# A change to a kernel

A Trainium2 kernel in raw Bass. Each change is traced through the code before it is run; then its result is given, and at the end why.

## The inputs

From the reference program:

~~~python
D_MODEL = 1024
BATCH = 1
SEQ = 512
DEPTH = 2
N_MIXERS = 2
RWKV_HEAD_SIZE = 64
RWKV_HEADS = D_MODEL // RWKV_HEAD_SIZE
DECAY_LORA = 64
AAA_LORA = 64
GATE_LORA = 160
GN_EPS = 64e-5
N_SHIFT_BRANCHES = 6
POOL_WINDOWS = (2, 4, 8, 16)
POOL_GROUPS = 4
POOL_GROUP_WIDTH = D_MODEL // POOL_GROUPS
PEER_HEADS = 8
N_KEYS = 128
N_EXPERTS = N_KEYS * N_KEYS
PEER_TOPK = 16
PEER_DK = 256
PEER_DK_HALF = PEER_DK // 2
PEER_BLOCK = 128
ALPHA = (2 * DEPTH) ** 0.25
BETA = (8 * DEPTH) ** -0.25
LN_EPS = 1e-5
N_MOD = 6
kernel_name = 'hybrid_rwkv7_pool_peer_deepnorm_adaln'
_drawn_inputs = setup_inputs
def setup_inputs(seed: int = 0) -> dict:
    key = jax.random.key(seed)
    ks = list(jax.random.split(key, 32))
    D = D_MODEL
    n_rwkv = (DEPTH + 1) // 2
    n_pool = DEPTH // 2
    H, N = RWKV_HEADS, RWKV_HEAD_SIZE
    return {
        'x': _normal(ks[0], (BATCH, SEQ, D), 1.0),
        'c': _normal(ks[1], (BATCH, D), 1.0),
        'ada_w': _normal(ks[2], (DEPTH, D, N_MOD * D), D ** -0.5),
        'ada_b': _normal(ks[3], (DEPTH, N_MOD * D), 0.02),
        'ln_g': 1.0 + _normal(ks[4], (DEPTH, 2, D), 0.05),
        'ln_b': _normal(ks[5], (DEPTH, 2, D), 0.02),
        'rw_mu': jax.random.uniform(ks[6], (n_rwkv, N_SHIFT_BRANCHES, D), jnp.float32),
        'rw_w_rkv': _normal(ks[7], (n_rwkv, 3, D, D), D ** -0.5),
        'rw_w0': jax.random.uniform(ks[8], (n_rwkv, D), jnp.float32, -6.0, -1.0),
        'rw_w1': _normal(ks[9], (n_rwkv, D, DECAY_LORA), 0.5 * D ** -0.5),
        'rw_w2': _normal(ks[10], (n_rwkv, DECAY_LORA, D), 0.5 * DECAY_LORA ** -0.5),
        'rw_a0': _normal(ks[11], (n_rwkv, D), 0.1),
        'rw_a1': _normal(ks[12], (n_rwkv, D, AAA_LORA), D ** -0.5),
        'rw_a2': _normal(ks[13], (n_rwkv, AAA_LORA, D), AAA_LORA ** -0.5),
        'rw_g1': _normal(ks[14], (n_rwkv, D, GATE_LORA), D ** -0.5),
        'rw_g2': _normal(ks[15], (n_rwkv, GATE_LORA, D), GATE_LORA ** -0.5),
        'rw_k_k': 0.85 + _normal(ks[16], (n_rwkv, D), 0.05),
        'rw_k_a': 1.0 + _normal(ks[17], (n_rwkv, D), 0.05),
        'rw_r_k': _normal(ks[18], (n_rwkv, H, N), 0.1),
        'rw_lnx_g': 1.0 + _normal(ks[19], (n_rwkv, D), 0.05),
        'rw_lnx_b': _normal(ks[20], (n_rwkv, D), 0.02),
        'rw_w_o': _normal(ks[21], (n_rwkv, D, D), BETA * D ** -0.5),
        'pl_w_in': _normal(ks[22], (n_pool, D, D), D ** -0.5),
        'pl_w_grp': _normal(ks[23], (n_pool, POOL_GROUPS, POOL_GROUP_WIDTH, POOL_GROUP_WIDTH), POOL_GROUP_WIDTH ** -0.5),
        'pl_scale': 1.0 + _normal(ks[24], (n_pool, D), 0.1),
        'pl_w_out': _normal(ks[25], (n_pool, D, D), BETA * D ** -0.5),
        'pe_w_q': _normal(ks[26], (DEPTH, D, PEER_HEADS * PEER_DK), D ** -0.5),
        'pe_keys': _normal(ks[27], (DEPTH, PEER_HEADS, 2, N_KEYS, PEER_DK_HALF), PEER_DK_HALF ** -0.5),
        'pe_u': _normal(ks[28], (DEPTH, N_EXPERTS, D), D ** -0.5),
        'pe_v': _normal(ks[29], (DEPTH, N_EXPERTS, D), BETA),
    }
def setup_inputs(seed=0):
    import zlib
    import numpy as np
    out = dict(_drawn_inputs(seed))
    spreads = {}
    factors = {'rw_w1': 2.95, 'rw_w2': 3.056, 'rw_a0': 3.197, 'rw_lnx_g': 3.126, 'rw_lnx_b': 4.54}
    for name, (base, spread) in spreads.items():
        noise = np.random.default_rng([zlib.crc32(name.encode()), seed]).standard_normal(out[name].shape)
        drawn = base * np.exp(spread * noise) if base else spread * noise
        out[name] = __import__('jax').numpy.asarray(drawn.astype(out[name].dtype))
    for name, factor in factors.items():
        out[name] = (out[name] * factor).astype(out[name].dtype)
    return out
~~~

## The kernel

This version passes the check below. Parts that the changes do not touch are left out, as marked.

~~~python
from contextlib import ExitStack
import concourse.bass as bass
from concourse import mybir
# ... lines 4 to 9 stand in the diff
P = 128
HEAD = 64
TOPK = 16
POOL_WINDOWS = (2, 4, 8, 16)
DEPTH = 2
# ... lines 15 to 17 left out
N_MOD = 6
# ... lines 19 to 21 left out
    def __init__(self, eng, sem, per=0):
        self.eng, self.sem, self.per, self.base, self.n, self.turn = eng, sem, per, 0, 0, None
# ... lines 24 to 26 left out
    def send(self, ins):
        ins.then_inc(self.sem, 1)
        self.n += 1
    def wait(self):
        if self.turn is None:
            self.eng.wait_ge(self.sem, self.base + self.n)
        else:
            self.eng.wait_ge(self.sem, self.turn * self.per + (self.base + self.n))
    def enter(self, turn, first=0):
# ... lines 36 to 41 left out
def signals(nc, ctx, prefix, made, last):
    def sem(name):
        made.append(nc.alloc_semaphore(prefix + name))
        return made[-1]
# ... lines 46 to 54 left out
    def __call__(self, name, shape, dtype=F32):
# ... lines 56 to 64 left out
FIRST_MODS = 2
BESIDE_PRODUCTS = DEPTH * N_MOD - FIRST_MODS
# ... lines 67 to 69 left out
HALF_P = P // 2
def scan_views(held):
    at, views = 0, {}
# ... lines 73 to 77 left out
def turn_x(pe, const, x_sb, banks, x_loaded, x_turned, h_made):
    TT, KT = x_sb.shape[1], x_sb.shape[2] // P
# ... lines 80 to 87 left out
def modulate(nc, dve, const, layer, which, banks, hT, at, x_turned, h_made):
    KT, S = hT.shape[1], 512
# ... lines 90 to 95 left out
def phase_rwkv_products(nc, made, const, arena, rw, xT, p, cols_in, const_in, heads_in, scan_in, ada, mod_rows):
    with ExitStack() as ctx:
        sem = signals(nc, ctx, "rwp_", made, False)
        KT, S = xT.shape[1], xT.shape[2]
        D = KT * P
        TT = S // P
        HALF = D // 2
        DL, AL, GL = p["w1"].shape[1], p["a1"].shape[1], p["g1"].shape[1]
        GR = GL - P
        NH = D // HEAD
        modT, ones = const["modT"], const["ones"]
# ... lines 107 to 109 left out
        xs = arena("xs", [P, 2, KT, S])
# ... lines 111 to 113 left out
        tw, ta, tg = arena("tw", [DL + 1, S]), arena("ta", [P, S]), arena("tg", [P, 2, S])
        sq, sig, mu1 = arena("sq", [P, 2, S]), arena("sig", [P, KT]), arena("mu1", [P, 48])
        mod_acc, to_sum, bias1 = arena("mod_acc", [P, D]), arena("to_sum", [P, KT, NH]), arena("bias1", [P, 2 * KT])
        held = rw["held"]
        w1 = held[:, 0:KT * DL].rearrange("p (k e) -> p k e", e=DL)
        a1 = held[:, KT * DL:KT * (DL + AL)].rearrange("p (k e) -> p k e", e=AL)
        g1 = held[:, KT * (DL + AL):KT * (DL + AL + GL)].rearrange("p (k e) -> p k e", e=GL)
        NF = 4
        first_w = [rw[n][:].rearrange("p k s -> p (k s)")[:, 2 * D * b:2 * D * b + 2 * D].rearrange("p (m k q) -> p m k q", m=2, q=P)
                   for n in ("kT", "aT") for b in range(2)]
        first_acc = [sq[:, b, 0:2 * P].rearrange("p (m q) -> p m q", q=P) for b in range(2)]
# ... lines 125 to 133 stand in the diff
        first_sums = [b[:, 0:2 * KT].rearrange("p (m k) -> p m k", k=KT) for b in (mod_bank, norm_bank)]
# ... lines 135 to 137 left out
        first_loaded = [sem(f"first{n}_loaded") for n in range(NF)]
        first_step, first_summed = sem("first_step"), sem("first_summed")
# ... lines 140 to 145 stand in the diff
        part_made, xs_made, product_done, evacuated = sem("part_made"), sem("xs_made"), sem("product_done"), sem("evacuated")
# ... lines 147 to 152 left out
        TG = S0 + 2 * TT
        GA = TG + 2
        TA = GA + TT
        GB = TA + 1
# ... lines 157 to 159 left out
        slot_of = {0: 0, 1: 1, 2: 0, 3: 1, 5: 1, 4: 0}
# ... lines 161 to 167 left out
        def w_at(n, k):
            at = KT * n + k
# ... lines 170 to 172 left out
        def _(sp):
# ... lines 174 to 177 left out
                    sp.dma_start(first_w[k % NF][:, m].rearrange("p k q -> p (k q)"), ada[m, k]).then_inc(first_loaded[k % NF], 16)
# ... lines 179 to 184 stand in the diff
            for k in range(KT):
# ... lines 186 to 194 left out
            sp.wait_ge(product_done, K0)
            for k in range(MORE, KT):
# ... lines 197 to 209 stand in the diff
            sp.dma_start(mod_rows.rearrange("(m p) -> m p", p=P), raw_rows).then_inc(rows_stored, 16)
# ... lines 211 to 214 left out
        def _(pool):
# ... lines 216 to 223 left out
        def _(dve):
# ... lines 225 to 289 left out
            for i, n in enumerate(xs_order):
# ... lines 291 to 302 left out
                for _ in range(mods_after.get(n, 0) * KT):
                    add_mod(mods)
# ... lines 305 to 311 stand in the diff
            dve.wait_ge(raw_made, 1)
            ch(v.tensor_copy(modT[:, two:], raw[:, two:]))
            for layer in range(DEPTH):
                for n in (1, 4):
                    m = layer * N_MOD + n
                    if m >= FIRST_MODS:
                        of_m = modT[:, m * KT:(m + 1) * KT]
                        ch(v.tensor_scalar(of_m, of_m, 1.0, None, ALU.add))
            dve.wait_ge(raw_turned, 1)
            v.tensor_copy(raw_rows, mod_bank[0:modT.shape[1], 0:P]).then_inc(rows_made, 1)
# ... lines 322 to 334 stand in the diff
                if k >= 2:
# ... lines 336 to 339 left out
            def room(n):
                if n >= RING:
                    pe.wait_ge(evacuated, n - RING + 1)
                return ring[n % RING]
            def product(width, terms):
                n = count[0]
                out = room(n)[0:width, :]
                for j, (lhsT, rhs) in enumerate(terms):
                    mm = pe.matmul(out, lhsT, rhs, start=(j == 0), stop=(j == len(terms) - 1))
                mm.then_inc(product_done, 1)
                count[0] += 1
# ... lines 351 to 405 left out
            product(DL, [(w1[:, k], xs[:, slot_of[3], k]) for k in range(KT)])
            sum_mod(7)
# ... lines 408 to 414 stand in the diff
                for t in range(TT):
                    product(P, [(tw[:, t * P:(t + 1) * P], w2[:, half * HALF:(half + 1) * HALF])])
# ... lines 417 to 442 stand in the diff
                product(P, [(a2[:, m * P:(m + 1) * P], ta[:])])
            assert count[0] == END
        @block.scalar
        def _(act):
            def take(n, out, func, width=P, bias=0.0):
                act.wait_ge(product_done, n + 1)
                nc.scalar.activation(out, ring[n % RING][0:width, :], func, bias=bias).then_inc(evacuated, 1)
            def take_v(j):
# ... lines 451 to 456 stand in the diff
            act.wait_ge(cols_loaded, 16)
# ... lines 458 to 474 stand in the diff
            nc.scalar.activation(rw["n16"][:], rw["n16"][:], ACT.Sqrt).then_inc(norm_root, 1)
            for half in range(2):
# ... lines 477 to 488 stand in the diff
    return cols.unsqueeze(2).to_broadcast([P, cols.shape[1], n])
def phase_rwkv_scan(nc, made, const, arena, rw, p, D, S, w_o, w_out):
    with ExitStack() as ctx:
        sem = signals(nc, ctx, "scan_", made, True)
        KT, TT = D // P, S // P
        NH = D // HEAD
        RH = NH // 2
        RT = RH * HEAD // P
        STREAMS, SH = 2, RH // 2
# ... lines 498 to 502 left out
        cols, ident = const["cols"], const["ident"]
# ... lines 504 to 546 left out
        q_done, q_taken, u_done, u_taken = sem("q"), sem("q_taken"), sem("u"), sem("u_taken")
# ... lines 548 to 594 left out
                    ins = g.tensor_scalar(factor[:, m], rw["aT"][:, n, c * P:(c + 1) * P], c_ka[:, n:n + 1], omka[:, n:n + 1],
                                          ALU.mult, ALU.add)
# ... lines 597 to 638 left out
                ch(v.tensor_tensor(t1[:], t0[:], chunk("aT", K), ALU.mult))
# ... lines 640 to 1009 left out
    D = ln_g.shape[0]
    g0 = (layer * N_MOD + 3 * which + 2) * D
    for name, row in (("gate", mod_rows[g0:g0 + D]), ("g_row", ln_g), ("b_row", ln_b)):
# ... lines 1013 to 1019 left out
    v, D = nc.vector, nt["square"].shape[1]
# ... lines 1021 to 1024 left out
    ch(v.scalar_tensor_tensor(out=t, in0=x, scalar=ALPHA, in1=t, op0=ALU.mult, op1=ALU.add, accum_out=total))
    v.tensor_scalar(nt["mean"][:, i:i + 1], total, -1.0 / D, None, ALU.mult).then_inc(nt["mean_made"], 1)
def norm_dev(nc, act, nt, i, t):
    a, D = nc.scalar, nt["square"].shape[1]
# ... lines 1029 to 1039 left out
    ch(v.scalar_tensor_tensor(out=t, in0=t, scalar=mean, in1=g_row[:], op0=ALU.add, op1=ALU.mult))
# ... lines 1041 to 1045 left out
        sem = signals(nc, ctx, "out0_", made, False)
        xt, gate, g_row, b_row = kept["x"], kept["gate"], kept["g_row"], kept["b_row"]
        TT, D = xt.shape[1], xt.shape[2]
        KT, S = D // P, TT * P
# ... lines 1050 to 1118 left out
def phase_pool_mixer(nc, made, const, arena, base, kept, w_in, load_norm, p):
    with ExitStack() as ctx:
        sem = signals(nc, ctx, "pool_", made, False)
        xt, gate, g_row, b_row = kept["x"], kept["gate"], kept["g_row"], kept["b_row"]
        TT, D = xt.shape[1], xt.shape[2]
        KT, S = D // P, TT * P
# ... lines 1125 to 1128 left out
        arena = Arena(nc, "pool", w_in["end"], arena.end)
# ... lines 1130 to 1142 left out
        ring, xb, cb = [ps[:, b] for b in range(KT)], [ps[:, 4], ps[:, 5]], ps[:, 6]
# ... lines 1144 to 1149 left out
        product_done, z_made, p_made = sem("product"), sem("z_made"), sem("p_made")
# ... lines 1151 to 1258 left out
        def _(dve):
# ... lines 1260 to 1315 left out
            for t in range(TT):
                dve.wait_ge(y_done, t + 1)
                norm_sum(nc, ch, nt, t, of_tile[t % 2], xt[:, t], gate)
                norm_out(nc, dve, ch, nt, t, of_tile[t % 2], xt[:, t], g_row, b_row)
HEAD_TILES = 7
BETWEEN_TILES = 8
# ... lines 1322 to 1334 stand in the diff
EXP_AT, TURN_AT = 4, 2
WITH_NORM = 3
FETCH_LAG = 3
def phase_peer(nc, made, const, arena, kept, pe_t, name, layer, w_q, keysT, uT, u_rows, v_tab, v_rows, mod_rows, w_dram, gelu_dram,
               load_norm, dst, w_next=None):
    with ExitStack() as ctx:
        sem = signals(nc, ctx, name + "_", made, True)
        x_sb = kept["x"]
        TT, D = x_sb.shape[1], x_sb.shape[2]
        KT, S = D // P, TT * P
        DT, GT = TT - 1, TT - 1
        SD = DT * P
        HEADS = w_q.shape[0]
        SLOTS = HEADS * TOPK
        ET = uT.shape[0]
        G = 4
        GROUPS = P // G
        A_TILE = GROUPS // BLOCK_TILES
        AT_BETWEEN = HEADS * HEAD_TILES
# ... lines 1354 to 1356 left out
        HALF, HALF_TILES, PIECES = GROUPS // 2, BLOCK_TILES // 2, 4
        assert LAST_TILES >= NU + HALF_TILES and GROUPS % BLOCK_TILES == 0
# ... lines 1359 to 1368 stand in the diff
        def dots_by(e):
            if e < AT_BETWEEN:
                n, r = divmod(e, HEAD_TILES)
                if n < 2:
# ... lines 1373 to 1392 stand in the diff
            return min(EARLY_ROWS + e + 1, SLOTS)
# ... lines 1394 to 1407 stand in the diff
        nt = norm_tiles(ending, sem, D, TT)
# ... lines 1409 to 1413 left out
        early = Arena(nc, arena.prefix + "a", shared, arena.end)
        over = Arena(nc, arena.prefix + "aover", shared, arena.end)
# ... lines 1416 to 1426 stand in the diff
        slots = early("slots", [P, 3, TT, SLOTS])
        idx_f = early("idx_f", [P, 2, TOPK])
        h_rows = [kept["gate"], kept["g_row"]]
# ... lines 1430 to 1439 left out
        pf = [kept[n][:, 0:SD] for n in ("gate", "g_row", "b_row")]
        assert len(pf) == NH
        acc = ctx.enter_context(nc.psum_tensor(f"{name}_acc", [P, TT, D], F32))
# ... lines 1443 to 1449 stand in the diff
        w_loaded = [sem("w0_loaded"), sem("w1_loaded")]
        q_done, q_taken, s_done, s_taken = sem("q_done"), sem("q_taken"), sem("s_done"), sem("s_taken")
        less_made, all_less, exp_made, slots_made = sem("less"), sem("all_less"), sem("exp"), sem("slots")
        slots_turned, slotT_made = sem("slots_turned"), sem("slotT")
# ... lines 1454 to 1468 left out
        h_rows_loaded, idx_made, dot_done, dots_gelu = sem("h_rows_loaded"), sem("idx"), sem("dot_done"), sem("dots_gelu")
        row_loaded = [sem(f"row{q}_loaded") for q in range(NG)]
        acc_made = sem("acc_made")
        h_copied, h_own_made, idx_moved, dots_moved = sem("h_copied"), sem("h_own"), sem("idx_moved"), sem("dots_moved")
        own_gelu, own_made, own_turned, own_taken, gated = sem("own_gelu"), sem("own"), sem("own_turned"), sem("own_taken"), sem("gated")
        with nc.Block() as block:
            @block.sync
            def _(sp):
# ... lines 1477 to 1504 left out
                def move_idx(n):
                    sp.wait_ge(idx_made, n + 1)
                    for c in range(COPIES):
                        at = n * TOPK + c * HEAD_OWN
                        sp.dma_start(idx_own[copies[c], n * HEAD_OWN:(n + 1) * HEAD_OWN],
                                     idx[own, 0, at:at + HEAD_OWN]).then_inc(idx_moved, 16)
                for n in range(2):
                    load_head(n)
# ... lines 1513 to 1519 stand in the diff
                for e in range(ET):
# ... lines 1521 to 1527 left out
                    if e == AT_BLOCKS + MOVE_AT:
                        sp.wait_ge(dot_done, MIXED)
                        to = dots_turned[own].rearrange("t (n c i) -> t n c i", c=COPIES, i=HEAD_OWN)
# ... lines 1531 to 1565 left out
            def _(pe):
                turn_x(pe, const, x_sb, ub, None, x_turned, h_made)
                pe.wait_ge(h_made, KT)
                def query(n):
                    pe.wait_ge(w_loaded[n % 2], 32 * (n // 2) + 32)
                    if n > 0:
                        pe.wait_ge(wlo_made, 2 * n)
# ... lines 1573 to 1579 stand in the diff
                            else:
                                pe.matmul(qb[s], whi[:, n % 2, k, cs], hhi[:, k], start=(k == 0), stop=False)
                                pe.matmul(qb[s], whi[:, n % 2, k, cs], hlo[:, k], start=False, stop=False)
                                mm = pe.matmul(qb[s], wlo[:, n % 2, k, cs], hhi[:, k], start=False, stop=(k == KT - 1))
                        mm.then_inc(q_done, 1)
# ... lines 1585 to 1592 stand in the diff
# ... lines 1593 to 1610 left out
                for e in range(ET):
# ... lines 1612 to 1617 left out
# ... lines 1618 to 1625 stand in the diff
                        pe.matmul(four[2][:, 0:OWN], dots_turned[own], const["ident"][own, own], start=True, stop=True).then_inc(own_turned, 1)
# ... lines 1627 to 1664 left out
            def _(act):
# ... lines 1666 to 1726 left out
                for q in range(NH):
                    act.wait_ge(u_loaded[q], 16)
                    a.activation(uhi[:, q], u[:, q], ACT.Copy).then_inc(uhi_made, 1)
                for e in range(ET):
                    n, r = divmod(e, HEAD_TILES)
                    if n < HEADS and r == 0:
                        take_query(n)
# ... lines 1734 to 1740 stand in the diff
                        gate_group(0)
                        gate_group(1)
                    if e == AT_BLOCKS + OWN_GELU_AT:
                        act.wait_ge(dots_moved, 16 * COPIES)
                        a.activation(dots_turned[own], dots_turned[own], ACT.Gelu).then_inc(own_gelu, 1)
# ... lines 1746 to 1782 left out
            def _(pool):
# ... lines 1784 to 1839 left out
                if w_next is not None:
                    for k in range(IN_EARLY):
                        pool.wait_ge(next_rounded, k + 1)
                        g.tensor_tensor(next_lo[:, k], next_raw[:, k], next_hi[:, k].bitcast(F32), ALU.subtract).then_inc(next_split, 1)
            @block.vector
            def _(dve):
                v = nc.vector
                ch = Chain(dve, s_dve)
# ... lines 1848 to 1861 stand in the diff
                    dve.wait_ge(row_loaded[at % NG], 16 * (at // NG + 1))
                    if s == 0:
                        v.tensor_scalar(acc_g, row[:, at % NG], p_g[:, 0:1], None, ALU.mult).then_inc(acc_made, 1)
# ... lines 1865 to 1868 left out
                n_dots, n_rows, may_dot = [0], 0, [0]
                def fill():
                    if n_dots[0] < may_dot[0]:
                        dot(n_dots[0])
                        n_dots[0] += 1
# ... lines 1874 to 1878 left out
                def top16(values, rest, out, index):
                    lists = range(len(values))
                    together([v.max(out[n][:, 0:8], values[n]) for n in lists])
                    together([v.match_replace(rest[n], out[n][:, 0:8], values[n], LOWEST) for n in lists] +
                             [v.max_index(index[n][:, 0:8], out[n][:, 0:8], values[n]) for n in lists])
                    together([v.max(out[n][:, 8:16], rest[n]) for n in lists])
                    together([v.max_index(index[n][:, 8:16], out[n][:, 8:16], rest[n]) for n in lists])
                for n in range(HEADS):
                    for s in range(2):
                        dve.wait_ge(s_taken, 2 * n + (s + 1))
                        if s == 1 or n > 1:
# ... lines 1890 to 1914 stand in the diff
                    v.tensor_scalar(idx[:, :, col], idx_f[:], float(layer * ET * P), None, ALU.add).then_inc(idx_made, 1)
# ... lines 1916 to 1921 stand in the diff
                v.tensor_tensor(heads, heads, spread(total[:], TOPK), ALU.mult).then_inc(slots_made, 1)
# ... lines 1923 to 1931 stand in the diff
                for n in range(DT * GROUPS):
# ... lines 1933 to 1935 left out
                    v.tensor_tensor(pair[n % 2], iota_p.unsqueeze(1).unsqueeze(1).to_broadcast([P, 2, G, P]),
                                    slotT[:, 1:3, n * G:(n + 1) * G].unsqueeze(3).to_broadcast([P, 2, G, P]), ALU.is_equal).then_inc(j_made, 1)
# ... lines 1938 to 1994 left out
def hybrid_trunk(nc, x, xT, ada, ln_g, ln_b, cols_in, const_in, heads_in, scan_in, rw_w_rkv, rw_w0, rw_w1, rw_w2, rw_a1, rw_a2,
# ... lines 1996 to 1998 left out
    S, D = x.shape
    KT, TT = D // P, S // P
# ... lines 2001 to 2007 left out
    const = dict(made=made, ident=made[:, 0:P], ones=made[:, P:2 * P], iota=made[:, 2 * P:3 * P],
                 cols=fixed("cols", [P, COLS]), cond=fixed("cond", [P, KT]),
                 **{n: fixed(n, [P, DEPTH * N_MOD * KT]) for n in ("modT", "mod_raw")})
# ... lines 2011 to 2013 left out
    first, second, third = [], [], []
    rwa = area("rw")
    rw = {n: rwa(n, [P, KT, S]) for n in ("rT", "kT", "aT")}
    rw.update({n: rwa(n, [P, TT, D]) for n in ("s", "v", "g")})
    rw.update(n16=rwa("n16", [D // HEAD, S]), held=rwa("held", [P, 2304]))
# ... lines 2019 to 2025 left out
    kept = dict(x=keep("x", [P, TT, D]), **{n: keep(n, [P, D]) for n in ("gate", "g_row", "b_row")})
# ... lines 2027 to 2032 left out
    def peer(layer, dst, w_next=None):
# ... lines 2034 to 2045 left out
    half, j = p % HALF_P, np.arange(HALF_P)[None, :]
    one = lambda x: np.broadcast_to(x, np.broadcast_shapes(x.shape, (P, 1))).astype(np.float32)
    heads = np.concatenate([one(np.arange(16)[None, :] == 2 * m + p // HEAD) for m in range(8)], 1)
# ... lines 2049 to 2065 left out
    first = made["ada"][:FIRST_MODS].reshape(FIRST_MODS, -1, P, x.shape[1] // P, P).transpose(0, 3, 2, 1, 4)
# ... lines 2067 to 2070 left out
    L, D, _ = w_q.shape
# ... lines 2072 to 2092 left out
~~~

## The check

Each version is built for the chip and then run in the instruction-level simulator with its race detector on. The run must end, and the outputs must be finite and agree with the reference within bounds. A version can fail by a data race, a semaphore race, a deadlock, NaN or inf, wrong values, a read of memory that it has not written, or a refusal by the build. The simulator fills memory that was never written with NaN and refuses most reads of bytes that still belong to an earlier tile.

## Change 1, to the kernel above

~~~diff
--- before.py
+++ after.py
@@ -4,6 +4,7 @@
 F32 = mybir.dt.float32
 F32R = mybir.dt.float32r
 U32 = mybir.dt.uint32
+BF16 = mybir.dt.bfloat16
 ALU = mybir.AluOpType
 ACT = mybir.ActivationFunctionType
 AX = mybir.AxisListType
@@ -125,9 +126,14 @@
         NG, NV = TT, 5 * KT
         mod_w = [rw[n][:, t] for n in ("g", "v") for t in range(NG)]
         NM = len(mod_w)
-        mod_sum = [mod_acc[:], rw["aT"][:].rearrange("p k s -> p (k s)")[:, 0:D]]
+        beside = rw["aT"][:].rearrange("p k s -> p (k s)")
+        mod_sum = [mod_acc[:], beside[:, 0:D]]
+        QUARTER = D // 4
+        mod_out = [beside[:, D + QUARTER * b:D + QUARTER * (b + 1)] for b in range(2)]
+        mod_row = beside[0:BESIDE_PRODUCTS * KT, D + 2 * QUARTER:D + 2 * QUARTER + P]
         raw_rows = sq[0:modT.shape[1], 0, 0:P]
-        w2, a2, g2a, g2b = w[0][0:DL + 1, :], w[1], w[2], w[3][0:GR, :]
+        w2, a2, g2a, g2b = w[0][0:DL + 1, :], w[1], w[2], w[3]
+        quarter = [slice(GR * q, GR * (q + 1)) for q in range(P // GR)]
         RING = 6
         ps = ctx.enter_context(nc.psum_tensor("rwp_ps", [P, 8, 512], F32))
         ring, mod_bank, norm_bank = [ps[:, b] for b in range(RING)], ps[:, 6], ps[:, 7]
@@ -140,6 +146,7 @@
         raw_taken, shifts_made = sem("raw_taken"), sem("shifts")
         mod_loaded = [sem(f"mod{n}_loaded") for n in range(NM)]
         mod_used, mod_summed, raw_made = sem("mod_used"), sem("mod_summed"), sem("raw_made")
+        mod_taken, mod_gathered, mod_turned = sem("mod_taken"), [sem(f"mod_gathered{b}") for b in range(2)], sem("mod_turned")
         raw_turned, rows_made, rows_stored = sem("raw_turned"), sem("rows_made"), sem("rows_stored")
         h_made, pad_made, row_made = sem("h_made"), sem("pad_made"), sem("row_made")
         w_loaded, lora_loaded, low_loaded = [sem(f"w{n}_loaded") for n in range(OWN + MORE)], sem("lora_loaded"), sem("low_loaded")
@@ -179,6 +186,13 @@
             def load_w(n, k):
                 slot, _ = w_at(n, k)
                 sp.dma_start(w[slot], p["w_rkv"][n][k * P:(k + 1) * P, :]).then_inc(w_loaded[slot], 16)
+            def gather_mod(n):
+                sp.wait_ge(mod_taken, n + 1)
+                if n >= 2:
+                    sp.wait_ge(mod_gathered[n % 2], 32 * (n // 2))
+                for c in range(2):
+                    sp.dma_start(mod_row[n * KT + c:n * KT + c + KT - 1:2],
+                                 mod_out[n % 2][0:P:GR, c * P:(c + 1) * P]).then_inc(mod_gathered[n % 2], 16)
             sp.dma_start(cols[:], cols_in).then_inc(cols_loaded, 16)
             load_first(0)
             sp.dma_start(const["made"][:], const_in).then_inc(const_loaded, 16)
@@ -197,13 +211,17 @@
                 load_w(1, k)
             for k in range(KT - MORE):
                 load_w(2, k)
+            for n in range(3):
+                gather_mod(n)
             sp.wait_ge(product_done, V0)
             for k in range(KT - MORE, KT):
                 load_w(2, k)
             sp.dma_start(w2[0:DL], p["w2"]).then_inc(low_loaded, 16)
             sp.dma_start(w2[DL:DL + 1], p["w0"].rearrange("(a d) -> a d", a=1)).then_inc(low_loaded, 16)
-            for dst, s in ((a2[0:AL, :], p["a2"]), (g2a, p["g2"][0:P, :]), (g2b, p["g2"][P:GL, :])):
+            for dst, s in ((a2[0:AL, :], p["a2"]), (g2a, p["g2"][0:P, :]), *((g2b[q], p["g2"][P:GL, :]) for q in quarter)):
                 sp.dma_start(dst, s).then_inc(low_loaded, 16)
+            for n in range(3, BESIDE_PRODUCTS):
+                gather_mod(n)
             sp.wait_ge(product_done, TA + 1)
             sp.dma_start(held[:, 0:scan_in.shape[1]], scan_in).then_inc(held_loaded, 16)
             sp.wait_ge(rows_made, 1)
@@ -305,7 +323,7 @@
                     mods += 1
             dve.wait_ge(norm_root, 1)
             ch(v.reciprocal(n16[:], n16[:]))
-            dve.wait_ge(mod_summed, BESIDE_PRODUCTS)
+            dve.wait_ge(mod_turned, 1)
             two = FIRST_MODS * KT
             ch(v.tensor_copy(raw[:, two:], mod_bank[:, 0:BESIDE_PRODUCTS * KT]))
             v.tensor_tensor(raw[:], raw[:], biasT, ALU.add).then_inc(raw_made, 1)
@@ -322,13 +340,13 @@
         @block.tensor
         def _(pe):
             count = [0]
-            def sum_column(n, k):
-                return pe.matmul(mod_bank[:, n * KT + k:n * KT + k + 1], mod_sum[n % 2][:, k * P:(k + 1) * P], ones[:, 0:1],
-                                 start=True, stop=True)
             def sum_mod(n):
                 pe.wait_ge(mod_used, KT * (n + 1))
-                for k in range(KT):
-                    mm = sum_column(n, k)
+                if n >= 1:
+                    pe.wait_ge(mod_taken, n)
+                for q in range(4):
+                    mm = pe.matmul(mod_bank[quarter[q], QUARTER * (n % 2):QUARTER * (n % 2 + 1)], ones[:, 0:GR],
+                                   mod_sum[n % 2][:, QUARTER * q:QUARTER * (q + 1)], start=True, stop=True, skip_group_check=True)
                 mm.then_inc(mod_summed, 1)
             def sum_first(k):
                 pe.wait_ge(first_step, KT * (k + 1))
@@ -408,7 +426,7 @@
             rest(2, 6)
             rest(2, 7)
             assert count[0] == S0
-            pe.wait_ge(low_loaded, 16 * 5)
+            pe.wait_ge(low_loaded, 16 * 8)
             pe.wait_ge(row_made, 1)
             pe.wait_ge(evacuated, TW + 1)
             for half in range(2):
@@ -417,26 +435,36 @@
             pe.wait_ge(xs_made, 5 * KT)
             product(P, [(g1[:, k, 0:P], xs[:, slot_of[5], k]) for k in range(KT)])
             sum_mod(8)
-            product(GR, [(g1[:, k, P:GL], xs[:, slot_of[5], k]) for k in range(KT)])
+            out = room(TG + 1)
+            for k in range(KT):
+                for q in quarter:
+                    mm = pe.matmul(out[q], g1[:, k, P:GL], xs[:, slot_of[5], k], start=(k == 0), stop=(k == KT - 1),
+                                   skip_group_check=True)
+            mm.then_inc(product_done, 1)
+            count[0] += 1
             def gates(half):
+                cs, at = slice(half * HALF, (half + 1) * HALF), (GA, GB)[half]
                 for t in range(TT):
-                    cs = slice(half * HALF, (half + 1) * HALF)
-                    product(P, [(tg[:, 0, t * P:(t + 1) * P], g2a[:, cs]), (tg[0:GR, 1, t * P:(t + 1) * P], g2b[:, cs])])
+                    pe.matmul(room(at + t), tg[:, 0, t * P:(t + 1) * P], g2a[:, cs], start=True, stop=False, skip_group_check=True)
+                for t in range(TT):
+                    pe.matmul(ring[(at + t) % RING], tg[quarter[t], 1, t * P:(t + 1) * P], g2b[quarter[t], cs], start=False, stop=True,
+                              skip_group_check=True).then_inc(product_done, 1)
+                count[0] += TT
             pe.wait_ge(evacuated, TG + 2)
             gates(0)
             pe.wait_ge(xs_made, 6 * KT)
-            pe.wait_ge(mod_used, KT * 10)
-            for k in range(KT):
-                mm = pe.matmul(room(TA)[0:AL, :] if k == 0 else ring[TA % RING][0:AL, :], a1[:, k], xs[:, slot_of[4], k],
-                               start=(k == 0), stop=(k == KT - 1), skip_group_check=True)
-                last = sum_column(9, k)
-            mm.then_inc(product_done, 1)
-            count[0] += 1
-            last.then_inc(mod_summed, 1)
+            sum_mod(9)
+            product(AL, [(a1[:, k], xs[:, slot_of[4], k]) for k in range(KT)])
             gates(1)
             pe.wait_ge(evacuated, TA + 1)
             pe.wait_ge(ta_padded, 1)
             for m in range(KT):
+                if m == 0:
+                    for b in range(2):
+                        pe.wait_ge(mod_gathered[b], 16 * BESIDE_PRODUCTS)
+                    rows_in = BESIDE_PRODUCTS * KT
+                    pe.wait_ge(mod_taken, BESIDE_PRODUCTS)
+                    pe.transpose(mod_bank[:, 0:rows_in], mod_row, const["ident"][0:rows_in, 0:rows_in]).then_inc(mod_turned, 1)
                 if m == KT // 2:
                     pe.wait_ge(raw_made, 1)
                     pe.transpose(mod_bank[0:modT.shape[1], 0:P], raw[:], const["ident"][:]).then_inc(raw_turned, 1)
@@ -451,6 +479,12 @@
                 half, t = divmod(j, TT)
                 n = V0 + j if j < RING else V6 + j - RING
                 take(n, rw["v"][:, t, half * HALF:(half + 1) * HALF], ACT.Copy)
+            def take_mod(n):
+                act.wait_ge(mod_summed, n + 1)
+                if n >= 2:
+                    act.wait_ge(mod_gathered[n % 2], 32 * (n // 2))
+                nc.scalar.activation(mod_out[n % 2], mod_bank[:, QUARTER * (n % 2):QUARTER * (n % 2 + 1)],
+                                     ACT.Copy).then_inc(mod_taken, 1)
             def take_gates(half):
                 for t in range(TT):
                     take((GA, GB)[half] + t, rw["g"][:, t, half * HALF:(half + 1) * HALF], ACT.Copy)
@@ -458,17 +492,25 @@
             nc.scalar.activation(sig[:], cols[:, AT_COND:AT_BIAS], ACT.Sigmoid).then_inc(sig_made, 1)
             for m in range(KT):
                 take(R0 + m, rw["rT"][:, m], ACT.Copy)
+            take_mod(0)
+            take_mod(1)
             for m in range(KT):
+                if m == KT - 1:
+                    take_mod(2)
                 act.wait_ge(product_done, K0 + m + 1)
                 if m >= 2:
                     act.wait_ge(norm_step, m - 1)
                 nc.scalar.activation(sq[:, m % 2], ring[(K0 + m) % RING], ACT.Square,
                                      scale=cols[:, 64 + m:65 + m]).then_inc(sq_made, 1)
                 take(K0 + m, rw["kT"][:, m], ACT.Copy)
+            take_mod(3)
             act.wait_ge(mod_used, NV)
+            for n in range(4, 7):
+                take_mod(n)
             for j in range(RING):
                 take_v(j)
             take(TW, tw[0:DL], ACT.Tanh, DL)
+            take_mod(7)
             for j in range(RING, KT):
                 take_v(j)
             act.wait_ge(norm_max, 1)
@@ -477,12 +519,14 @@
                 for t in range(TT):
                     take(S0 + half * TT + t, rw["s"][:, t, half * HALF:(half + 1) * HALF], ACT.Sigmoid)
             take(TG, tg[:, 0], ACT.Sigmoid)
-            take(TG + 1, tg[0:GR, 1], ACT.Sigmoid, GR)
+            take_mod(8)
+            take(TG + 1, tg[:, 1], ACT.Sigmoid)
+            take_mod(9)
             act.wait_ge(mod_used, BESIDE_PRODUCTS * KT)
             take_gates(0)
             take(TA, ta[0:AL], ACT.Copy, AL)
             take_gates(1)
-            act.wait_ge(mod_summed, BESIDE_PRODUCTS)
+            act.wait_ge(mod_turned, 1)
             for m in range(KT):
                 take(A0 + m, rw["aT"][:, m], ACT.Sigmoid, bias=cols[:, 56 + m:57 + m])
 def spread(cols, n):
@@ -1322,13 +1366,16 @@
 BLOCK_TILES = 16
 NU, NH, NL = 6, 3, 4
 TURN = 12
-NG = 7
+NG = 8
 OWN = 32
 COPIES = 4
 FIRST_DOTS = 8
-HEAD_DOTS = 8
-BETWEEN_DOTS = 3
-LAST_DOTS = 16
+HEAD_DOTS = 12
+BETWEEN_DOTS = 8
+BEFORE_EXP = 5
+LAST_DOTS = 8
+FULL_ROWS = 4
+CAND = FULL_ROWS * TOPK + (TOPK - FULL_ROWS) * FULL_ROWS
 EARLY_ROWS = 8
 ACT_GATES = 3
 MOVE_AT, OWN_GELU_AT, OWN_TURN_AT, DOTS_END = 14, 16, 20, 8
@@ -1359,10 +1406,10 @@
         UD = SD - OWN
         OT, OWN_SLOTS, HEAD_OWN = DT - 1, SLOTS // COPIES, TOPK // COPIES
         DOTS = SLOTS + OWN_SLOTS
-        MIXED = FIRST_DOTS + 2 * OWN_SLOTS
+        MIXED = FIRST_DOTS + (HEADS - 2) * HEAD_DOTS + BETWEEN_DOTS
         own = slice(P - OWN, P)
         copies = [slice(OWN * c, OWN * (c + 1)) for c in range(COPIES)]
-        AT_DOTS = FIRST_DOTS + (HEADS - 2) * HEAD_DOTS + BETWEEN_DOTS
+        AT_DOTS = MIXED
         IN_BLOCKS = DOTS - LAST_DOTS - AT_DOTS
         V_TURNS = (ET - NU - 2) // TURN
         assert V_TURNS * TURN + NU + 2 == ET
@@ -1373,20 +1420,27 @@
                     return FIRST_DOTS * r // HEAD_TILES if n == 1 else 0
                 return FIRST_DOTS + HEAD_DOTS * (n - 2) + HEAD_DOTS * r // HEAD_TILES
             if e < AT_BLOCKS:
-                return AT_DOTS - BETWEEN_DOTS
+                return AT_DOTS - BETWEEN_DOTS + max(0, min(e - AT_BETWEEN - 2, BETWEEN_DOTS))
             if e < AT_LAST:
                 return AT_DOTS + IN_BLOCKS * (e - AT_BLOCKS) // (DT * BLOCK_TILES)
             return min(DOTS - LAST_DOTS + 3 * (e - AT_LAST), DOTS)
         def dot_of(m):
             if m < FIRST_DOTS:
                 return False, m
+            q, i = divmod(m - FIRST_DOTS, HEAD_DOTS)
+            if q < HEADS - 2:
+                if i % 3 == 1:
+                    return True, HEAD_OWN * q + i // 3
+                return False, FIRST_DOTS + q * (HEAD_DOTS - HEAD_OWN) + i - (i + 1) // 3
             if m < MIXED:
-                return (m - FIRST_DOTS) % 2 == 1, (m - FIRST_DOTS) // 2 + (FIRST_DOTS if (m - FIRST_DOTS) % 2 == 0 else 0)
+                return True, OWN_SLOTS - (MIXED - m)
             return False, m - OWN_SLOTS
         def ready_with(heads):
             if heads == HEADS:
                 return DOTS
-            return 0 if heads == 0 else FIRST_DOTS + 2 * HEAD_OWN * heads
+            if heads < 2:
+                return TOPK * heads
+            return FIRST_DOTS + HEAD_DOTS * min(heads, HEADS - 2) + HEAD_OWN * (heads == HEADS - 1)
         def rows_by(e):
             return min(max(0, 2 * (e - AT_LAST - DOTS_END - 1)), EARLY_ROWS)
         def rows_after(e):
@@ -1394,14 +1448,15 @@
         hhi, hlo = pe_t["hhi"], pe_t["hlo"]
         slotT = arena("slotT", [P, 3, SD])
         over_row, over_h = Arena(nc, name + "nx", arena.offset, arena.end), Arena(nc, name + "nh", arena.offset, arena.end)
-        row, h_own = arena("row", [P, NG, D]), arena("h_own", [P, D])
-        dots_turned = h_own[:, 0:SLOTS]
+        row = arena("row", [P, NG, D])
+        x_own = row[:, NG - 1]
         if w_next is not None:
             next_raw, next_lo = over_row("w", [P, KT, D]), over_h("w", [P, KT, D], F32R)
             assert over_row.offset <= arena.offset
             next_hi = Arena(nc, name + "nhi", pe_t["at"], arena.end)("w", [P, KT, D], F32R)
         idx, dots = arena("idx", [P, 2, SLOTS], U32), arena("dots", [P, SLOTS])
         idx_own, dots_own = arena("idx_own", [P, OWN_SLOTS], U32), arena("dots_own", [P, OWN_SLOTS])
+        dots_turned = idx[:, 0].bitcast(F32)
         gate_g, p_g = arena("gate_g", [P, SLOTS]), arena("p_g", [P, SLOTS])
         same, ending = Arena(nc, arena.prefix + "same", arena.offset, arena.end), Arena(nc, arena.prefix + "n", arena.offset, arena.end)
         norm = {n: ending(n, [P, D]) for n in ("gate", "g_row", "b_row")}
@@ -1416,11 +1471,12 @@
         hT, wq = early("hT", [P, KT, S]), early("wq", [P, 2, KT, 2 * P])
         whi, wlo = over("whi", [P, 2, KT, 2 * P], F32R), over("wlo", [P, 2, KT, 2 * P], F32R)
         keyT, qT = early("keyT", [P, 2, 2, P]), early("qT", [P, 2, 2, S])
-        hot = early("hot", [P, 2, TT, TOPK, TOPK])
-        cand, crest = (kept[n][:].rearrange("p (t a b) -> p t a b", a=TOPK, b=TOPK) for n in ("b_row", "gate"))
+        hot = early("hot", [P, 2, TT, TOPK, TOPK], BF16)
+        cand, crest = (kept[n][:, 0:TT * CAND].rearrange("p (t c) -> p t c", c=CAND) for n in ("b_row", "gate"))
         sc, rest = early("sc", [P, 2, TT, P]), kept["g_row"][:].rearrange("p (s t k) -> p s t k", t=TT, k=P)
         val, pos = early("val", [P, 2, TT, TOPK]), early("pos", [P, 2, TT, TOPK], U32)
-        posf = early("posf", [P, 2, TT, TOPK])
+        posf, posd = early("posf", [P, 2, TT, TOPK + 2], BF16), early("posd", [P, TT, TOPK], BF16)
+        starts = early("starts", [P, 2, TOPK])
         best, bpos = early("best", [P, TT, TOPK]), early("bpos", [P, TT, TOPK], U32)
         half_u, half_f = early("half_u", [P, 2, TT * TOPK], U32), early("half_f", [P, 2, TT * TOPK])
         total = early("total", [P, TT * HEADS])
@@ -1443,7 +1499,8 @@
         ub = [acc[:, DT - 1, b * 512:(b + 1) * 512] for b in range(2)]
         h_g = acc_g = acc[:, GT]
         four = [acc[:, b // 2, (b % 2) * 512:(b % 2 + 1) * 512] for b in range(4)]
-        qb, sb = four[0:2], [b.rearrange("p (t k) -> p t k", k=P) for b in four[2:4]]
+        qb, sb = four[0:2], [b.rearrange("p (t k) -> p t k", k=P) for b in four[0:2]]
+        h_own = acc[:, 1]
         hb = [b.rearrange("p (t i) -> p t i", i=P) for b in four[0:2]]
         iota_p = four[3][:, 0:P]
         x_turned, h_made, hhi_made, hlo_made = sem("x_turned"), sem("h_made"), sem("hhi"), sem("hlo")
@@ -1513,7 +1570,7 @@
                 for e in range(NU):
                     load_u(e)
                 for c in range(COPIES):
-                    sp.dma_start(h_own[copies[c]], x_sb[own, OT]).then_inc(h_copied, 16)
+                    sp.dma_start(x_own[copies[c]], x_sb[own, OT]).then_inc(h_copied, 16)
                 for n in range(2):
                     at = (layer * N_MOD + 3 + n) * D
                     sp.dma_start(h_rows[n][:], mod_rows[at:at + D].partition_broadcast(P)).then_inc(h_rows_loaded, 16)
@@ -1573,7 +1630,7 @@
                     for s in range(2):
                         cs = slice(s * P, (s + 1) * P)
                         if n > 0:
-                            pe.wait_ge(q_taken, 2 * n + (s - 1))
+                            pe.wait_ge(s_taken, 2 * n + (s - 1))
                         for k in range(KT):
                             if n == 0:
                                 mm = pe.matmul(qb[s], wq[:, 0, k, cs], hT[:, k], start=(k == 0), stop=(k == KT - 1))
@@ -1585,8 +1642,6 @@
                 def scores(n):
                     for s in range(2):
                         pe.wait_ge(q_taken, 2 * n + (s + 1))
-                        if n > 0:
-                            pe.wait_ge(s_taken, 2 * n + (s - 1))
                         for t in range(TT):
                             mm = pe.matmul(sb[s][:, t], qT[:, n % 2, s, t * P:(t + 1) * P], keyT[:, n % 2, s], start=True, stop=True)
                         mm.then_inc(s_done, 1)
@@ -1618,8 +1673,10 @@
                     if e == AT_BLOCKS - TURN_AT + 1:
                         pe.wait_ge(slots_made, 1)
                         for q in range(3):
+                            if q == 2:
+                                pe.wait_ge(slotT_made, 1)
                             for t in range(DT):
-                                mm = pe.transpose(four[q][:, t * P:(t + 1) * P], slots[:, q, t], const["ident"][:])
+                                mm = pe.transpose(four[q % 2][:, t * P:(t + 1) * P], slots[:, q, t], const["ident"][:])
                             mm.then_inc(slots_turned, 1)
                     if e == AT_BLOCKS + OWN_TURN_AT:
                         pe.wait_ge(own_made, 1)
@@ -1734,7 +1791,7 @@
                     if e == AT_BLOCKS - TURN_AT + 1:
                         for q in range(3):
                             act.wait_ge(slots_turned, q + 1)
-                            a.activation(slotT[:, q], four[q][:, 0:SD], ACT.Copy).then_inc(slotT_made, 1)
+                            a.activation(slotT[:, q], four[q % 2][:, 0:SD], ACT.Copy).then_inc(slotT_made, 1)
                     tile_step(e)
                     if e == AT_BLOCKS - TURN_AT + 1:
                         act.wait_ge(slotT_made, 3)
@@ -1848,14 +1905,19 @@
                 modulate(nc, dve, const, layer, 3, ub, hT, 0, x_turned, h_made)
                 dve.wait_ge(h_rows_loaded, 32)
                 dve.wait_ge(h_copied, 16 * COPIES)
-                ch(v.scalar_tensor_tensor(out=h_own[:], in0=h_rows[1][:], scalar=1.0, in1=h_own[:], op0=ALU.add, op1=ALU.mult))
+                ch(v.scalar_tensor_tensor(out=x_own, in0=h_rows[1][:], scalar=1.0, in1=x_own, op0=ALU.add, op1=ALU.mult))
                 ch.send(v.scalar_tensor_tensor(out=h_rows[1][:], in0=h_rows[1][:], scalar=1.0, in1=x_sb[:, GT], op0=ALU.add, op1=ALU.mult))
-                ch(v.tensor_tensor(h_own[:], h_own[:], h_rows[0][:], ALU.add))
+                ch.send(v.tensor_tensor(h_own, x_own, h_rows[0][:], ALU.add))
+                ch.send(v.memset(posf[:, :, :, 0:2], 0.0))
+                ch.send(v.tensor_scalar(starts[:, 1], const["iota"][:, 0:TOPK], float(FULL_ROWS * (FULL_ROWS - 1)), None, ALU.add))
+                ch.wait()
+                ch.send(v.scalar_tensor_tensor(out=starts[:, 0], in0=const["iota"][:, 0:TOPK], scalar=float(FULL_ROWS), in1=starts[:, 1],
+                                               op0=ALU.mult, op1=ALU.min))
                 ch(v.tensor_tensor(h_g, h_rows[1][:], h_rows[0][:], ALU.add))
                 def dot(m):
                     mine, s = dot_of(m)
                     dve.wait_ge(row_loaded[m % NG], 16 * (m // NG + 1))
-                    v.scalar_tensor_tensor(out=row[:, m % NG], in0=row[:, m % NG], scalar=1.0, in1=h_own[:] if mine else h_g, op0=ALU.mult,
+                    v.scalar_tensor_tensor(out=row[:, m % NG], in0=row[:, m % NG], scalar=1.0, in1=h_own if mine else h_g, op0=ALU.mult,
                                            op1=ALU.mult, accum_out=(dots_own if mine else dots)[:, s:s + 1]).then_inc(dot_done, 1)
                 def add_row(s):
                     at = DOTS + s
@@ -1890,25 +1952,31 @@
                             may_dot[0] = 0 if n == 0 else FIRST_DOTS + HEAD_DOTS * (n - 1)
                         top16([sc[:, s, t] for t in range(TT)], [rest[:, s, t] for t in range(TT)],
                               [val[:, s, t] for t in range(TT)], [pos[:, s, t] for t in range(TT)])
-                    v.tensor_copy(posf[:], pos[:]).then_inc(less_made, 1)
-                    dve.wait_ge(less_made, n + 1)
-                    first = val[:, 0].unsqueeze(3).to_broadcast([P, TT, TOPK, TOPK])
-                    second = val[:, 1].unsqueeze(2).to_broadcast([P, TT, TOPK, TOPK])
-                    ch(v.tensor_tensor(cand[:], first, second, ALU.add))
-                    flat = lambda x, t: x[:, t].rearrange("p a b -> p (a b)")
-                    top16([flat(cand, t) for t in range(TT)], [flat(crest, t) for t in range(TT)],
+                    at = FULL_ROWS * TOPK
+                    for rows_of, cols_of, to in ((slice(0, FULL_ROWS), TOPK, slice(0, at)), (slice(FULL_ROWS, TOPK), FULL_ROWS, slice(at, CAND))):
+                        shape = [P, TT, rows_of.stop - rows_of.start, cols_of]
+                        ch.send(v.tensor_tensor(cand[:, :, to].rearrange("p t (a b) -> p t a b", b=cols_of),
+                                                val[:, 0, :, rows_of].unsqueeze(3).to_broadcast(shape),
+                                                val[:, 1, :, 0:cols_of].unsqueeze(2).to_broadcast(shape), ALU.add))
+                    v.tensor_copy(posf[:, :, :, 2:], pos[:]).then_inc(less_made, 1)
+                    ch.wait()
+                    top16([cand[:, t] for t in range(TT)], [crest[:, t] for t in range(TT)],
                           [best[:, t] for t in range(TT)], [bpos[:, t] for t in range(TT)])
                     col = slice(n * TOPK, (n + 1) * TOPK)
                     ch(v.tensor_tensor(slots[:, 0, :, col], best[:], best[:, :, 0:1].to_broadcast([P, TT, TOPK]), ALU.subtract))
                     bflat = bpos[:].rearrange("p t k -> p (t k)")
-                    ch.send(v.tensor_scalar(half_u[:, 0], bflat, 4, None, ALU.logical_shift_right))
-                    ch(v.tensor_scalar(half_u[:, 1], bflat, TOPK - 1, None, ALU.bitwise_and))
+                    ch.send(v.tensor_scalar(half_u[:, 1], bflat, float(FULL_ROWS * TOPK), float(TOPK - FULL_ROWS), ALU.is_lt, ALU.mult))
+                    ch.send(v.tensor_scalar(half_u[:, 0], bflat, 2, None, ALU.logical_shift_right))
+                    dve.wait_ge(less_made, n + 1)
+                    ch(v.tensor_tensor(posd[:], posf[:, 0, :, 2:], posf[:, 0, :, 1:TOPK + 1], ALU.subtract))
+                    ch(v.scalar_tensor_tensor(out=half_u[:, 1], in0=half_u[:, 1], scalar=FULL_ROWS - 1, in1=bflat, op0=ALU.bitwise_or,
+                                              op1=ALU.bitwise_and))
                     ch(v.tensor_copy(half_f[:], half_u[:]))
-                    ranks = const["iota"][:, 0:TOPK].unsqueeze(1).to_broadcast([P, TT * TOPK, TOPK])
-                    for s in range(2):
+                    for s, (ranks, op, by) in enumerate(((starts[:, 0], ALU.is_le, posd[:]), (const["iota"][:, 0:TOPK], ALU.is_equal, posf[:, 1, :, 2:]))):
                         hs = hot[:, s].rearrange("p t a b -> p (t a) b")
-                        ch(v.tensor_tensor(hs, ranks, half_f[:, s].unsqueeze(2).to_broadcast([P, TT * TOPK, TOPK]), ALU.is_equal))
-                        ch(v.tensor_tensor(hot[:, s], hot[:, s], posf[:, s].unsqueeze(2).to_broadcast([P, TT, TOPK, TOPK]), ALU.mult))
+                        ch(v.tensor_tensor(hs, ranks.unsqueeze(1).to_broadcast([P, TT * TOPK, TOPK]),
+                                           half_f[:, s].unsqueeze(2).to_broadcast([P, TT * TOPK, TOPK]), op))
+                        ch(v.tensor_tensor(hot[:, s], hot[:, s], by.unsqueeze(2).to_broadcast([P, TT, TOPK, TOPK]), ALU.mult))
                         ch(v.tensor_reduce(slots[:, 1 + s, :, col], hot[:, s], AX.X, ALU.add))
                     ch(v.scalar_tensor_tensor(out=idx_f[:], in0=slots[:, 1, OT:GT + 1, col], scalar=float(P), in1=slots[:, 2, OT:GT + 1, col],
                                               op0=ALU.mult, op1=ALU.add))
@@ -1916,6 +1984,9 @@
                 v.sem_inc(all_less, 1)
                 assert n_dots[0] == AT_DOTS - BETWEEN_DOTS
                 heads = slots[:, 0].rearrange("p t (h k) -> p (t h) k", k=TOPK)
+                may_dot[0] = AT_DOTS
+                for _ in range(BEFORE_EXP):
+                    fill()
                 dve.wait_ge(exp_made, 1)
                 ch(v.tensor_reduce(total[:], heads, AX.X, ALU.add))
                 ch(v.reciprocal(total[:], total[:]))
@@ -1923,9 +1994,9 @@
                 dve.wait_ge(slots_made, 1)
                 ch.send(v.tensor_copy(gate_g[:], slots[:, 0, GT]))
                 ch(v.tensor_copy(p_g[own], slots[own, 0, OT]))
-                may_dot[0] = AT_DOTS
-                for _ in range(BETWEEN_DOTS):
+                for _ in range(BETWEEN_DOTS - BEFORE_EXP):
                     fill()
+                dve.wait_ge(dot_done, MIXED)
                 v.tensor_copy(iota_p, const["iota"][:]).then_inc(iota_made, 1)
                 dve.wait_ge(iota_made, 1)
                 dve.wait_ge(slotT_made, 3)
~~~

### Trace

1. Hunks in order.
- BF16 is named. `mod_out`, `mod_row` are carved from `rw["aT"]`; `g2b` becomes all of `w[3]`; `quarter` gives four 32-partition slices.
- Semaphores `mod_taken`, `mod_gathered[2]`, `mod_turned`; SP `gather_mod`; eight low loads.
- PE: `sum_mod` in four column tiles of `mod_bank`; TG+1 replicated on four quadrants; `gates` in row tiles; a transpose of `mod_row`. ACT: `take_mod`.
- PEER: NG 8, HEAD_DOTS 12, BETWEEN_DOTS 8, a new `dot_of`; `x_own` is row slot 7; `h_own` is PSUM `acc[:, 1]`; `dots_turned` lies over `idx[:, 0]`.
- PEER: `sb` shares banks with `qb`; CAND = 112 candidates; bf16 `hot`, `posf`, `posd`; `starts`; slot transposes on two banks.

2. Does `beside` overlap itself? It has 8·512 = 4096 columns. `mod_sum[1]` is 0..1023, `mod_out` is 1024..1535, and `mod_row` is 1536..1663 on partitions 0..79 (BESIDE_PRODUCTS = 10, KT = 8). The earlier tenant `first_w` is finished when DVE's `sum_first` has made its last `first_step`; what holds the first write of `mod_sum[1]` behind it is left out. The later tenant, `take(A0 + m, rw["aT"][:, m])`, follows `act.wait_ge(mod_turned, 1)`.

3. Layout of the sums. Quarter q holds D columns 256q..256q+255, replicated on 32 partitions. The gather takes partitions 0, 32, 64, 96 and columns c·128, into rows 8n+c, +2, +4, +6. Row 8n+k with k = 2q+c is the wanted chunk. For n = 9, c = 1 the slice is 73:80:2, four rows. The transpose gives [128, 80], with column 8n+k as the old code had it.

4. Could PE and ACT meet in bank 6? `sum_mod(n)` waits `mod_taken` n, so n-1 has been read before the bank is written. The Trainium skill makes any two engines in one bank and quadrant an error; this wait excludes it. The final transpose waits `mod_taken` 10, the DVE copy waits `mod_turned`, and the second transpose waits `raw_made`. Each `start=True` clears only bits, and nothing accumulates there.

5. Gather counts: each gather adds 32. Gather 2 waits 32 on semaphore 0, gather 9 waits 128 on semaphore 1; the final wait is 160 = 5·32 on each. Each increment batch is waited for before the next one, so no partial count can satisfy a wait. `take_mod(n)` has the same wait before it overwrites `mod_out`.

6. Does the tail of the first phase deadlock? PE: TG, `sum_mod(8)`, TG+1, `gates(0)`, `sum_mod(9)`, TA. ACT: TG, `take_mod(8)`, TG+1, `take_mod(9)`, gates. `gates(0)` needs room up to GA+3, thus `evacuated` GA+3-5 = TG, below the TG+2 already waited for. TA needs TG+1. So PE reaches `sum_mod(9)` with no gate taken. SP gathers 9 after `mod_taken` 10, before its TA+1 wait, and PE asks for the gathers after `gates(1)`. That closes. Calls of `sum_mod(0..6)` lie in lines left out; their new waits against ACT's ring order cannot be checked here. From ACT: sums 4 to 6 must precede product TW, whose room needs V0, and `sum_mod(7)` visibly follows TW.

7. Gate tiles. TG+1 writes quadrants of one bank with `start=(k == 0)`; each quadrant is its own zero region. `take(TG + 1, tg[:, 1])` reads 128 written partitions. In `gates` the four K=32 products use row tiles t on four different banks, each opened by a full K=128 product with `start=True`. MATMULs complete in program order per the Trainium skill, and different row tiles never share a bank. Low loads: w2, w0, a2, g2a and four copies = 8, matching `16 * 8`.

8. PEER dots. `MIXED` = 8+72+8 = 88. For q, i = 1, 4, 7, 10 gives own 4q..4q+3; the other i give 8+8q..8+8q+7; m = 80..87 give own 24..31; m = 88 gives slot 56; m = 159 gives 127. Each appears once. `ready_with(1)` = 16 reaches slot 12 and own 2; `ready_with(7)` = 84 reaches own 27. Both lie inside the heads known.

9. Does `assert n_dots[0] == AT_DOTS - BETWEEN_DOTS` (80) hold? The body of `together` is left out. `top16` has four `together` calls, so one fill each would give 8 in head 1 (from s = 1) and 12 in heads 2 to 7: 8+72 = 80. The constants agree with that reading. Then 5+3 fills give 88, which satisfies `dve.wait_ge(dot_done, MIXED)`. `dots_by(63)` = 85, the five that need no exp.

10. `x_own` in row slot 7: the old arena had seven rows then `h_own`, so the bytes are the same. The first fetch there needs an index from DVE, made after `ch.wait()` closes the read of `x_own`. `h_own` fills banks 2 and 3; `sb` and the slot transposes have moved to banks 0 and 1, and `iota_p` in bank 3 waits for all 88 dots. The dot instruction has one PSUM input, which is legal.

11. Shared `qb`/`sb`: `scores(n)` waits `q_taken` 2n+s+1 before overwriting; `query(n)` waits `s_taken` 2n+s-1, the same bank's scores of head n-1. It would deadlock if PE issued query(n+1) ahead of scores(n); the loop is left out, while ACT takes query n at r == 0.

12. `dots_turned` over `idx[:, 0]`: its write waits `dot_done` 88, which covers every own dot, so the fetches through `idx_own`, and before them the moves out of `idx[own, 0]`, are done. The GT fetches would use `idx[:, 1]`; those lines are left out.

13. Candidates: a pair in the top 16 has (i+1)(j+1) ≤ 16, so i ≥ 4 forces j ≤ 2: 64+48 cover it. `starts` = min(4i, i+12) = 0, 4, 8, 12, 16, 17, ..., compared with bpos>>2, selects rows up to the right one; `posd` telescopes from the zero pad. Magnitudes are at most 127, exact in bf16, and the reduce writes fp32 slots. Column mask: 12|3 = 15 below 64, 3 above; 64 is a multiple of 4. Is the immediate 3 raw in `scalar_tensor_tensor` with `bitwise_or`? The Trainium skill says raw-bit mode leaves scalars unconverted, and an integer is passed; how the builder encodes it is not shown.

14. Orders on DVE: `pos` is copied before `less_made`, waited before the next head; `val` reads end at `ch.wait()` before `top16`. Transpose q = 2 into bank 0 waits `slotT_made` 1. These close.

15. Weighing: no printed line yields a fault. The riskiest new access is `h_own` in `acc[:, 1]`, closed by `dve.wait_ge(dot_done, MIXED)` and the move of `sb` to banks 0 and 1. Unseen PE orders leave some deadlock risk. The forecast is a pass.

Verdict before the run: it passes the check (chance of passing: 73 in 100).

### Result

The version passed the check.

## Why change 1 passed

A near version failed with a data race:

~~~text
RaceCondition: Single-core race (core 0)
WRITE(peer0_acc) without proper synchronization with prior op READ(peer0_acc) which is DVE instruction #1348, but this WRITE is only synchronized with DVE instructions through #1345.
[cut]
~~~

From that version to this one:

~~~diff
--- before.py
+++ after.py
@@ -1997,4 +1997,5 @@
                 for _ in range(BETWEEN_DOTS - BEFORE_EXP):
                     fill()
+                dve.wait_ge(dot_done, MIXED)
                 v.tensor_copy(iota_p, const["iota"][:]).then_inc(iota_made, 1)
                 dve.wait_ge(iota_made, 1)
~~~

The place most easily broken is PSUM `acc[:, 1]`. This change puts `h_own` there, while `iota_p` is `four[3][:, 0:P]`, that is, columns 512 to 639 of the same `acc[:, 1]`. In the earlier kernel `h_own` lay in the SBUF arena, so the dots and the copy into `iota_p` shared no bytes.

`dot_of` makes the last eight dots before that copy, 80 to 87, own dots, which read `h_own`. Five are issued before `dve.wait_ge(exp_made, 1)`. The other three, 85 to 87, follow the `p_g` copy, and `v.tensor_copy(iota_p, const["iota"][:])` comes next on the same engine. Each dot increments `dot_done`, so `dve.wait_ge(dot_done, MIXED)` with MIXED = 8 + 72 + 8 = 88 holds the write until all three have finished.

The near version lacks only that line. Its message reports a write of `peer0_acc` against a read by DVE instruction #1348, with synchronization only through #1345. The three-instruction gap fits the last three dots, so #1348 is likely dot 87 and the write likely the `iota_p` copy; the message names neither.

The Trainium skill warns of same-engine read-after-write. The near version on a chip: not run.

The trace in hindsight. The forecast was right. Step 10 decided it, with the count of 88 in steps 8 and 9; step 15 named the access and the line that closes it.

One phrase is false. Step 7: "different row tiles never share a bank". That holds within one `gates` call. GB = TA + 1 = GA + 5, so `gates(1)` at t = 1 uses ring slot GA + 6, the bank of `gates(0)` at t = 0: row tile 1 after row tile 0. `room` makes it wait for evacuation first.

Steps 2, 4, 6, 9, 11 and 12 rested partly on left-out lines. The pass settles, for the simulator, the deadlock doubts of steps 6 and 11, the fill count of step 9 and the immediate of step 13.

To carry over. When an operand moves into a PSUM region that a later instruction of the same engine overwrites, count the reads issued after the last wait and check that a wait or an explicit drain covers the last of them before the write.
